# A change to a kernel

A Trainium2 kernel in raw Bass for eight cores. Each change is traced through the code before it is run; then its result is given, and at the end why.

## The inputs

From the reference program:

~~~python
D_MODEL = 1024
BATCH = 16
SEQ = 2048
DEPTH = 2
N_MIXERS = 2
GRID_W = 64
RMS_EPS = 1e-6
GN_EPS = 1e-6
ROPE_THETA = 10000.0
RET_HEADS = 4
RET_QK_DIM = D_MODEL // RET_HEADS
RET_V_DIM = 2 * RET_QK_DIM
RET_CHUNK = 128
RET_QK_W = RET_HEADS * RET_QK_DIM
RET_V_W = RET_HEADS * RET_V_DIM
RET_IN_W = 2 * RET_QK_W + 2 * RET_V_W
ATTN_HEAD_DIM = 128
ATTN_Q_HEADS = D_MODEL // ATTN_HEAD_DIM
ATTN_KV_HEADS = 2
ATTN_GROUP = ATTN_Q_HEADS // ATTN_KV_HEADS
ATTN_IN_W = (ATTN_Q_HEADS + 2 * ATTN_KV_HEADS) * ATTN_HEAD_DIM
Q_BLOCK = 128
D_FF = 4 * D_MODEL
N_RET_LAYERS = (DEPTH + 1) // 2
N_ATTN_LAYERS = DEPTH // 2
kernel_name = "hybrid_retention_gqa_axial_encoder"
def setup_inputs(seed: int = 0) -> dict:
    key = jax.random.key(seed)
    ks = jax.random.split(key, 16)
    f32 = jnp.float32
    def w(k, shape, fan_in):
        return jax.random.normal(k, shape, f32) * (fan_in ** -0.5)
    def gain(k, shape):
        return 1.0 + 0.05 * jax.random.normal(k, shape, f32)
    base = jnp.log(-jnp.log(1.0 - 2.0 ** (-5.0 - jnp.arange(RET_HEADS, dtype=f32))))
    return {
        "x": jax.random.normal(ks[0], (BATCH, SEQ, D_MODEL), f32),
        "norm_mix": gain(ks[1], (DEPTH, D_MODEL)),
        "norm_mlp": gain(ks[2], (DEPTH, D_MODEL)),
        "mlp_w1": w(ks[3], (DEPTH, D_MODEL, D_FF), D_MODEL),
        "mlp_w2": w(ks[4], (DEPTH, D_FF, D_MODEL), D_FF),
        "ret_w_in": w(ks[5], (N_RET_LAYERS, D_MODEL, RET_IN_W), D_MODEL),
        "ret_w_out": w(ks[6], (N_RET_LAYERS, RET_V_W, D_MODEL), RET_V_W),
        "ret_decay_fwd": base[None, :] + 0.05 * jax.random.normal(ks[7], (N_RET_LAYERS, RET_HEADS), f32),
        "ret_decay_bwd": base[None, :] + 0.05 * jax.random.normal(ks[8], (N_RET_LAYERS, RET_HEADS), f32),
        "attn_w_in": w(ks[9], (N_ATTN_LAYERS, D_MODEL, ATTN_IN_W), D_MODEL),
        "attn_w_out": w(ks[10], (N_ATTN_LAYERS, D_MODEL, D_MODEL), D_MODEL),
        "attn_q_norm": gain(ks[11], (N_ATTN_LAYERS, ATTN_HEAD_DIM)),
        "attn_k_norm": gain(ks[12], (N_ATTN_LAYERS, ATTN_HEAD_DIM)),
        "final_norm": gain(ks[13], (D_MODEL,)),
    }
~~~

## The kernel

This version passes the check below. Parts that the changes do not touch are left out, as marked.

~~~python
import contextlib
import numpy as np
import concourse.bass as bass
import concourse.mybir as mybir
from concourse.bass_utils import run_bass_kernel_spmd
F32 = mybir.dt.float32
BF16 = mybir.dt.bfloat16
AF = mybir.ActivationFunctionType
ALU = mybir.AluOpType
AX = mybir.AxisListType
NCORES = 8
D = 1024
SEQ = 2048
NSEQ = 2
KB = 1024
NCT = 2 * 256 + 256 + 256 + 4 + 128
NRING = 6
R0 = 64 * KB
# ... lines 19 to 25 stand in the diff
    return q + o
# ... lines 27 to 47 left out
def build():
    nc = bass.Bass("TRN2", target_bir_lowering=False)
    def din(name, shape):
        return nc.dram_tensor(name, list(shape), F32, kind="ExternalInput").ap()
# ... lines 52 to 67 left out
    yg_d = nc.dram_tensor("yg_scr", [SEQ, 2048], BF16, kind="Internal").ap()
    xn_d = nc.dram_tensor("xn_scr", [SEQ, D], BF16, kind="Internal").ap()
    at_d = nc.dram_tensor("at_scr", [SEQ, 512], F32, kind="Internal").ap()
    with contextlib.ExitStack() as es:
        def zone(name, nbytes):
            return es.enter_context(nc.sbuf_tensor("sb_" + name, [128, nbytes // 4], F32))
# ... lines 74 to 80 left out
        ps = es.enter_context(nc.psum_tensor("psall", [128, 8, 512], F32))
# ... lines 82 to 93 left out
        def M(off, dims, dt):
            return view(Mz, off, dims, dt)
        X = M(0, [16, D], F32)
        uT = view(uTz, 0, [8, SEQ], BF16)
        U = view(Uz, 0, [2, D], BF16)
# ... lines 99 to 101 left out
        ident = view(stz, 0, [128], BF16)
# ... lines 103 to 133 left out
        qT = M(R0, [2, SEQ], BF16)
        kT = M(R0 + 8 * KB, [2, SEQ], BF16)
        vR = M(R0 + 16 * KB, [16, 512], BF16)
        TF = [M(R0 + (32 + 2 * i) * KB, [512], F32) for i in range(7)]
# ... lines 138 to 143 stand in the diff
        CSA = M(R0 + 37 * KB, [2, 8, 64], F32)
        TQA = [M(R0 + 41 * KB, [2, 2, 2, 128], F32), view(Uz, 0, [2, 2, 2, 128], F32)]
        XS = M(R0 + 36 * KB, [2, D], F32)
        UX = M(R0 + 44 * KB, [D], BF16)
        kTa = M(R0, [2, SEQ], BF16)
# ... lines 149 to 152 left out
        ON = M(R0 + 30 * KB, [2, 4, 128], BF16)
# ... lines 154 to 156 left out
        KR = M(R0 + 45312, [2, 2, 2, 128], BF16)
# ... lines 158 to 164 left out
        def P(b):
            return ps[:, b, :]
        def P2(b):
            return ps[:, b:b + 2, :].rearrange("p a b -> p (a b)")
        def Pb(b):
            return ps[:, b, :].bitcast(BF16)
        def sem(name):
            return es.enter_context(nc.semaphore(name))
        p_tr, p_v, p_qk, p_kt, p_sb, p_sf, p_sc, p_y, p_g, p_o, p_h, p_w2, p_kv, p_q, p_s, p_av, p_op = [
            sem("p_" + n) for n in "tr v qk kt sb sf sc y g o h w2 kv q s av op".split()]
        a_rs, a_v, a_kz, a_yn, a_sg, a_gr, a_relu, a_exp, a_kv, a_qsq, a_krs, a_qrs, a_hc, a_lg, a_x, a_lo = [
# ... lines 176 to 179 left out
        g_rope, g_qx, g_yg, g_h, g_k, g_kr, g_q, g_qr, g_at = [
# ... lines 181 to 184 left out
        m_ring = [sem("m_ring%d" % i) for i in range(NRING)]
        m_ringb = [sem("m_ringb%d" % i) for i in range(NRING)]
        m_g = [sem("m_g%d" % i) for i in range(2)]
        m_xs = [sem("m_xs%d" % i) for i in range(8)]
        m_xl = [sem("m_xl%d" % i) for i in range(8)]
        m_out = [sem("m_out%d" % i) for i in range(8)]
        m_yg = [sem("m_yg%d" % i) for i in range(4)]
# ... lines 192 to 203 stand in the diff
        for i, ld in enumerate(loads):
# ... lines 205 to 218 left out
        def n_add(s, k, c):
            return 144 * s + 16 * k + c
        def n_u(s, k, c):
            return 48 * s + 16 * k + c
# ... lines 223 to 228 left out
        def u_ready(e, s, k, c):
            e.wait_ge(m_tu[c % 2], 16 * (n_u(s, k, c) // 2 + 1))
# ... lines 231 to 240 left out
        tile_step = {(u[0], u[1]): unit_step[i] for i, u in enumerate(units) if u[2] == 1}
        def rot_b(c):
            return Bq[c % 2 if c < Q_FIRST else 0]
# ... lines 244 to 250 stand in the diff
                    return e.matmul(out, w, x, start=start, stop=stop, skip_group_check=True)
                return e.matmul(out, w, x, start=start, stop=stop)
            def first_transposes(c):
                b = c % 4
                e.wait_ge(d_u, c + 1)
# ... lines 256 to 347 left out
            def gate(hh, b, i, w):
                c = 2 * b + i
                if c < 2:
                    e.wait_ge(d_rope, 2 * (8 * hh + 7))
                elif c == 2:
                    e.wait_ge(a_kz, 8 * hh + 7)
                else:
                    e.wait_ge(d_gt, 16 * hh + (1 if c == 4 else c - 1))
                for k in range(8):
                    ins = mm(P(bank_gate(c)), uT[:, k, c * 128:(c + 1) * 128], w[:, k, :], k == 0, k == 7)
                ins.then_inc(p_g, 1)
# ... lines 359 to 385 left out
            def retention_head(s, h):
# ... lines 387 to 415 left out
                for b in range(8):
                    if b != 1:
                        gate(hh, b, 0, w)
                    if b == 0:
# ... lines 420 to 426 stand in the diff
                        gate(hh, 1, 0, w)
# ... lines 428 to 440 stand in the diff
                    elif c == 1:
                        e.wait_ge(d_adt, 8 * (4 * s + 4))
# ... lines 443 to 454 stand in the diff
                if q == 0:
                    for c in range(4 * t, 4 * t + 4):
                        u_ready(e, s, 2 * l, c)
                for m in range(8):
                    n = base + 8 * order + m
                    if q == 0 and order == 0 and m < 4:
                        if l == 0:
                            e.wait_ge(d_gt, 16 * (4 * s + 4))
                            e.wait_ge(a_yn, 16 * (4 * s + 4))
                        else:
                            e.wait_ge(a_exp, STEPS * (s + 1))
                    else:
                        e.wait_ge(a_relu, n - 3)
# ... lines 468 to 471 left out
            def mlp_w2(s, l, q):
# ... lines 473 to 476 left out
                for c in range(16):
                    bk = 4 + 2 * (c % 2)
# ... lines 479 to 481 left out
                    if c < 2 and l == 1 and q == 0:
                        e.wait_ge(d_ev, 64 * (s + 1))
                        e.wait_ge(d_oadd, 32 * (s + 1))
                    else:
                        e.wait_ge(d_add, n_add(s, 1 + 4 * l + q, c) - 1)
                    for k in range(8):
                        for hf in range(2):
                            ins = mm(P(bk + hf), h1[:, k, c * 128:(c + 1) * 128], w[k // 4][:, k % 4, hf * 512:(hf + 1) * 512],
                                     k == 0, k == 7)
# ... lines 491 to 496 stand in the diff
                        has_weights(e, ("w1", s, 4 * l + q, i))
# ... lines 498 to 524 stand in the diff
                ins.then_inc(p_kv, 1)
            def q_half(s, c, hf, n):
                w = ring_cols(slot_of[("aq", s, 0, hf)])
                if c == 0 and hf == 0:
                    e.wait_ge(d_add, n_add(s, 4, 15))
# ... lines 530 to 537 left out
            def free_spare(s, n):
# ... lines 539 to 555 stand in the diff
                else:
                    e.wait_ge(d_oadd, 32 * s + 2 * c + hf + 1)
            def out_half(s, c, hf, n):
                if c % 4 == 0 and hf == 0:
                    qb = c // 4
                    e.wait_ge(m_on[0], 16 * (16 * s + 4 * qb + 4))
                    e.wait_ge(m_on[1], 16 * (16 * s + 4 * qb + 4))
                    if c == 0:
# ... lines 564 to 570 stand in the diff
                    w = ring_rows(slot_of[("ao", s, 0, h // 4)])
                    ins = mm(P(bank_of_unit(n)), uT[:, h, c * 128:(c + 1) * 128], w[:, h % 4, hf * 512:(hf + 1) * 512], h == 0, h == 7)
# ... lines 573 to 575 left out
            def spare_work(s):
                for i, (kind, c, hf) in enumerate(units):
# ... lines 578 to 589 stand in the diff
                    if h == 0 and i == 0:
# ... lines 591 to 608 stand in the diff
                    h, i = (n // 8) % 8, n % 8
                    hq = 32 * s + n // 8
                    if n + 2 < STEPS:
# ... lines 612 to 617 stand in the diff
                        e.wait_ge(d_va, 1 + s)
                    for a in range(4):
                        if i == 0 and a % 2 == 0 and n > 0:
                            e.wait_ge(d_ev, 2 * hq - 1 + a // 2)
                        bk, lo = 4 + a // 2, (a % 2) * 130
                        for j in range(2):
                            kt = 2 * i + j
# ... lines 625 to 630 stand in the diff
# ... lines 631 to 634 left out
        def scalar_program(e):
# ... lines 636 to 674 left out
            def retention_head(s, h):
# ... lines 676 to 722 left out
                def sg_second(n, m):
                    e.wait_ge(a_lo, m)
                    return mine(e.activation(SG[n % 4], SG[n % 4], AF.Ln, bias=onev))
                def sg_third(n, m):
                    e.wait_ge(a_lo, m)
                    e.activation(SG[n % 4], SG[n % 4], AF.Exp, scale=-1.0).then_inc(a_sg, 1)
# ... lines 729 to 734 left out
                def normalised(b, i):
# ... lines 736 to 742 left out
                    e.activation(TF[3 + n % 3], P(bank_y(n)), AF.Identity, scale=grs[:, b % 2, i:i + 1],
                                 bias=gnm[:, b % 2, i:i + 1]).then_inc(a_yn, 1)
                for b in range(9):
# ... lines 746 to 758 stand in the diff
# ... lines 759 to 775 left out
            def mlp(s, l):
                for q in range(4):
# ... lines 778 to 792 left out
                    for c in range(16):
# ... lines 794 to 800 left out
                        if q == 3 and l == 1:
# ... lines 802 to 816 stand in the diff
# ... lines 817 to 819 left out
                e.activation(KR[:, (c // 2) % 2, :, :, :], pk, AF.Square)
                e.copy(va[:, c:c + 2, :, 0:128], pv).then_inc(a_kv, 1)
# ... lines 822 to 872 left out
        def vector_program(e):
# ... lines 874 to 955 left out
            def gated(hh, b, i):
                n = 16 * hh + 2 * b + i
                e.wait_ge(a_sg, n + 1)
                e.tensor_tensor(SG[n % 4], P(bank_gate(n)), SG[n % 4], op=ALU.mult).then_inc(d_gt, 1)
            def retention_head(s, h):
# ... lines 961 to 990 left out
# ... lines 991 to 1018 stand in the diff
                n = 32 * (8 * s + 4 * l + q) + 8 * t + m
                e.wait_ge(a_relu, n + 1)
# ... lines 1021 to 1031 left out
            def out_square(s, c):
                k = n_u(s, 2, c)
                e.wait_ge(d_oadd, 32 * s + 2 * c + 2)
                e.wait_ge(m_tu[c % 2], 16 * (k // 2))
                e.scalar_tensor_tensor(U[:, c % 2, :], X[:, c, :], 1.0, X[:, c, :], op0=ALU.mult, op1=ALU.mult,
                                       accum_out=ssn[:, c:c + 1]).then_inc(d_osq, 1)
            def mlp(s, l):
                for q in range(4):
# ... lines 1040 to 1051 stand in the diff
                            scale_u(s, 2, 15, G[:, GS[s][3], :])
# ... lines 1053 to 1055 left out
                    if q == 3 and l == 0:
                        e.wait_ge(d_h, 64 * (2 * s + 1))
                        e.wait_ge(g_h, 64 * (2 * s + 1))
                        if s == 0:
# ... lines 1060 to 1065 stand in the diff
                            kv_sums(s, c - 5)
                        add_tile(s, 1 + 4 * l + q, c, p_w2, 16 * (8 * s + 4 * l + q) + c + 1)
                        if s == 0 and l == 0 and q in (1, 2) and c % 4 == 3:
                            next_x_scale(8 * (q - 1) + 3 + c // 4)
# ... lines 1070 to 1075 stand in the diff
                    e.wait_ge(m_tu[c % 2], 16 * (n_u(s, 1, c) // 2))
                    scale_u(s, 1, c, G[:, GS[s][2], :])
                else:
                    e.wait_ge(a_rs, n_rs(s, 3, c))
# ... lines 1080 to 1086 stand in the diff
                if c > 0:
                    e.wait_ge(g_kr, n)
# ... lines 1089 to 1091 left out
                ins.then_inc(d_kab, 1)
# ... lines 1093 to 1126 left out
            def head_out(s, hq):
# ... lines 1128 to 1133 left out
                if hq >= 2:
                    e.wait_ge(m_on[hq % 2], 16 * (16 * s + hq // 2))
                e.wait_ge(d_lo, m)
                for a in range(2):
                    e.tensor_tensor(on[:, 2 * a:2 * a + 2, :], pv[a][:, :, 0:128],
# ... lines 1139 to 1150 stand in the diff
                        head_out(s, n // 8 - 1)
                    for i in units_at.get(n - 1, ()):
# ... lines 1153 to 1155 left out
                        else:
                            out_add(s, c, hf, 2 * Q_FIRST + i)
                            if hf == 1:
                                out_square(s, c)
# ... lines 1160 to 1168 stand in the diff
            e.tensor_copy(ident, tid).then_inc(d_c, 1)
# ... lines 1170 to 1181 left out
        def gpsimd_program(e):
            issued = [0]
            def load_weights(n=1):
                for _ in range(n):
# ... lines 1186 to 1191 left out
                    if i >= NRING:
                        done, of = last_use(loads[i - NRING])
# ... lines 1194 to 1368 left out
        def sync_program(e):
            def gain(s, i):
                e.dma_start(out=G[:, GS[s][i], :], in_=gains_d[i]).then_inc(m_g[GS[s][i]], 16)
# ... lines 1372 to 1381 left out
            def store_y(hh, h, c):
                n = 16 * hh + c
                e.wait_ge(g_yg, n + 1)
                e.dma_start(out=yg_d[c * 128:(c + 1) * 128, h * 512:(h + 1) * 512], in_=YGN[:, n % 4, :]).then_inc(m_yg[n % 4], 16)
            def load_y(s, c):
                yl = c if c < 4 else 4 + c % 4
# ... lines 1388 to 1390 left out
                    e.wait_ge(p_y, 64 * s + 56)
# ... lines 1392 to 1400 stand in the diff
                if c == 6:
# ... lines 1402 to 1404 left out
                        e.wait_ge(m_yg[i], 16 * (16 * s + 16))
# ... lines 1406 to 1415 stand in the diff
                    for c in range(16):
# ... lines 1417 to 1425 left out
                    if h == 0 and s == 0:
                        gain(s, 1)
            def retention_out(s):
                load_y(s, 4)
# ... lines 1430 to 1437 stand in the diff
                        load_x(s, c + 4)
                    if 4 <= c < 12:
                        load_y(s, c + 4)
                gain(s, 2) if s == 0 else None
            def tables_in(half):
                rows = slice(half * 1024, (half + 1) * 1024)
                if half == 0:
                    e.dma_start(out=QKG.rearrange("p a b -> p (a b)"), in_=qkg_d).then_inc(m_qkg, 16)
# ... lines 1446 to 1453 left out
            def next_x(c):
# ... lines 1455 to 1460 left out
                e.dma_start(out=XS[:, c % 2, :], in_=x_d[1, c * 128:(c + 1) * 128, :]).then_inc(m_xs[c % 2], 16)
            def next_x_out(c):
                e.wait_ge(d_x, c + 1)
                e.dma_start(out=xn_d[c * 128:(c + 1) * 128, :], in_=UX).then_inc(m_ux, 16)
            def next_u(c):
                if c == 0:
# ... lines 1467 to 1475 stand in the diff
                    tables_in(0)
# ... lines 1477 to 1485 left out
                            next_x(c + 2)
# ... lines 1487 to 1500 stand in the diff
                    table_k(s, 2)
                    table_q(s, 0)
# ... lines 1503 to 1515 stand in the diff
                        e.dma_start(out=y_d[s, c * 128:(c + 1) * 128, :], in_=X[:, c, :]).then_inc(m_out[c % 8], 16)
            def table_k(s, c):
                n = 8 * s + c // 2
                if c >= 4:
                    e.wait_ge(d_kab, n - 1)
                elif c == 2:
                    e.wait_ge(d_u, 16 + n_u(s, 0, 15) + 1)
# ... lines 1523 to 1532 left out
            def table_q(s, c):
                if c >= 2:
# ... lines 1535 to 1581 stand in the diff
                if c == 1:
                    gain(0, 0)
                if c == 4:
                    e.wait_ge(m_ring[0], 16)
                if c >= 8:
                    e.wait_ge(d_u, c - 7)
                e.dma_start(out=XS0[:, c % 8, :], in_=x_d[0, c * 128:(c + 1) * 128, :]).then_inc(m_xs[c % 8], 16)
# ... lines 1589 to 1670 left out
~~~

## The check

Each version is built for the chip and then run in the instruction-level simulator with its race detector on. The run must end, and the outputs must be finite and agree with the reference within bounds. A version can fail by a data race, a semaphore race, a deadlock, NaN or inf, wrong values, a read of memory that it has not written, or a refusal by the build. The simulator fills memory that was never written with NaN and refuses most reads of bytes that still belong to an earlier tile.

## Change 1, to the kernel above

~~~diff
--- before.py
+++ after.py
@@ -19,7 +19,7 @@
 STEPS = 256
 Q_FIRST = 4
 def spare(n):
-    return 5 if n % 8 == 0 else 1
+    return (3, 3, 2, 0, 0, 3, 3, 2, 0, 0, 0, 3, 3, 2, 0, 0)[n % 16]
 def spare_units():
     q = [("q", c, hf) for c in range(Q_FIRST, 16) for hf in range(2)]
     o = [("o", c, hf) for c in range(12) for hf in range(2)]
@@ -138,6 +138,8 @@
         SG = [TF[0], TF[1], TF[2], TF[6]]
         YL = [M(i * 4 * KB, [16, 128], BF16) for i in (2, 3, 4, 5)] + [
             M(R0 + i * 4 * KB, [16, 128], BF16) for i in range(4)]
+        YT = [M(R0 + (16 + 4 * i) * KB, [16, 128], BF16) for i in range(2)]
+        XB = [M(R0 + (36 + 2 * i) * KB, [D], BF16) for i in range(4)]
         h1 = M(R0, [8, SEQ], BF16)
         RL = [M(R0 + 32 * KB, [512], F32), M(R0 + 34 * KB, [512], F32)]
         QKG = M(R0 + 36 * KB, [4, 64], F32)
@@ -192,12 +194,13 @@
         m_yl = [sem("m_yl%d" % i) for i in range(8)]
         m_tk = [sem("m_tk%d" % i) for i in range(2)]
         m_atw = [sem("m_atw%d" % i) for i in range(2)]
-        m_tu = [sem("m_tu%d" % i) for i in range(2)]
-        m_xt = [sem("m_xt%d" % i) for i in range(4)]
-        m_kr = [sem("m_kr%d" % i) for i in range(4)]
-        m_qr = [sem("m_qr%d" % i) for i in range(2)]
+        m_tu = [sem("d_tu%d" % i) for i in range(2)]
+        m_xt = [sem("a_xt%d" % i) for i in range(4)]
+        d_kt = [sem("d_kt%d" % i) for i in range(2)]
+        p_tu, p_ty, p_tk, p_tq, p_to, p_tx, d_ty = [sem(n) for n in "p_tu p_ty p_tk p_tq p_to p_tx d_ty".split()]
+        m_qr = [sem("d_tq%d" % i) for i in range(2)]
         m_tq = [sem("m_tq%d" % i) for i in range(2)]
-        m_on = [sem("m_on%d" % i) for i in range(2)]
+        m_on = [sem("d_to%d" % i) for i in range(2)]
         loads = weight_loads()
         slot_of, full_a, full_b = {}, {}, {}
         na, nb = [0] * NRING, [0] * NRING
@@ -244,7 +247,13 @@
         def rot_q(c):
             return QR[c if c < Q_FIRST else c % 2]
         def bank_of_unit(n):
-            return (4, 5, 2, 3)[n % 4] if n < 2 * Q_FIRST else 6 + n % 2
+            return 4 + n % 4 if n < 2 * Q_FIRST else 6
+        def bank_u(k, c):
+            return (2 + c % 2, 2, 7)[k]
+        def bank_k(c):
+            return 3 if c < 12 else 7
+        def bank_q(c):
+            return 6 if c < Q_FIRST else 7
         def tensor_program(e):
             def mm(out, w, x, start, stop, shared=False):
                 if shared:
@@ -420,7 +429,8 @@
                         k_transposes(hh, 1)
                         k_transposes(hh, 0)
                         state_back(hh, 2)
-                    gate(hh, b, 1, w)
+                    if b != 1:
+                        gate(hh, b, 1, w)
                     if b == 0:
                         state_back(hh, 1)
                         scores(hh, 0)
@@ -428,13 +438,89 @@
                     if b < 7:
                         state_forward(hh, b)
                         scores(hh, b + 1)
+                    if b == 1:
+                        gate(hh, 1, 1, w)
                     y_tile(hh, b, 0)
                     y_tile(hh, b, 1)
+            used7 = [None]
+            def take7(done, of):
+                if used7[0]:
+                    e.wait_ge(*used7[0])
+                used7[0] = (done, of)
+            def transpose_u(s, k, c):
+                n = n_u(s, k, c)
+                e.wait_ge(d_u, 16 + n + 1)
+                if k == 2:
+                    take7(m_tu[c % 2], 16 * (n // 2 + 1))
+                elif k == 1 and c > 0:
+                    e.wait_ge(m_tu[(c - 1) % 2], 16 * ((n - 1) // 2 + 1))
+                elif k == 1:
+                    e.wait_ge(a_relu, 128 * (2 * s + 1))
+                elif c >= 2:
+                    e.wait_ge(m_tu[c % 2], 16 * (n // 2))
+                else:
+                    e.wait_ge(a_yn, 16 * (4 * s + 4))
+                for j in range(8):
+                    ins = e.transpose(Pb(bank_u(k, c))[:, j * 128:(j + 1) * 128], U[:, c % 2, j * 128:(j + 1) * 128], ident)
+                ins.then_inc(p_tu, 1)
+            def transpose_y(s, c):
+                yl = c if c < 4 else 4 + c % 4
+                e.wait_ge(m_yl[yl], 16 * (s + 1) if c < 4 else 16 * (3 * s + c // 4))
+                if c > 0:
+                    e.wait_ge(d_ty, 16 * s + c)
+                else:
+                    e.wait_ge(d_gt, 16 * (4 * s + 4))
+                for j in range(16):
+                    ins = e.transpose(Pb(j // 8)[:, (j % 8) * 128:(j % 8 + 1) * 128], YL[yl][:, j, :], ident)
+                ins.then_inc(p_ty, 1)
+            def transpose_k(s, c):
+                n = 8 * s + c // 2
+                e.wait_ge(g_kr, n + 1)
+                if c >= 12:
+                    take7(d_kt[(c // 2) % 2], 16 * (4 * s + c // 4 + 1))
+                    e.wait_ge(d_qab, 32 * s + 2 * Q_FIRST)
+                elif c == 0:
+                    e.wait_ge(a_relu, 128 * (2 * s + 1))
+                else:
+                    e.wait_ge(d_kt[(c // 2 - 1) % 2], 16 * (4 * s + (c - 2) // 4 + 1))
+                for h in range(2):
+                    for j in range(2):
+                        ins = e.transpose(Pb(bank_k(c))[:, (2 * h + j) * 128:(2 * h + j + 1) * 128], KR[:, (c // 2) % 2, j, h, :], ident)
+                ins.then_inc(p_tk, 1)
+            def transpose_q(s, c):
+                e.wait_ge(g_qr, 16 * s + c + 1)
+                if c >= Q_FIRST:
+                    take7(m_qr[c % 2], 16 * (8 * s + c // 2 + 1))
+                elif c == 0:
+                    e.wait_ge(d_qab, 32 * s + 2 * Q_FIRST)
+                else:
+                    e.wait_ge(m_qr[(c - 1) % 2], 16 * (8 * s + (c - 1) // 2 + 1))
+                for h in range(8):
+                    ins = e.transpose(Pb(bank_q(c))[:, h * 128:(h + 1) * 128], rot_q(c)[:, h, :], ident)
+                ins.then_inc(p_tq, 1)
+            def transpose_o(s, hq):
+                e.wait_ge(d_ev, 2 * (32 * s + hq) + 2)
+                take7(m_on[hq % 2], 16 * (16 * s + hq // 2 + 1))
+                for a in range(4):
+                    ins = e.transpose(Pb(7)[:, a * 128:(a + 1) * 128], ON[:, hq % 2, a, :], ident)
+                ins.then_inc(p_to, 1)
+            def transpose_x(c):
+                e.wait_ge(m_xs[4 + c % 4], 16 * (c // 4 + 3))
+                if c >= 2:
+                    e.wait_ge(m_xt[(c - 2) % 4], 16 * ((c - 2) // 4 + 1))
+                else:
+                    e.wait_ge(a_relu, 256)
+                for j in range(8):
+                    ins = e.transpose(Pb(c % 2)[:, j * 128:(j + 1) * 128], XB[c % 4][:, j * 128:(j + 1) * 128], ident)
+                ins.then_inc(p_tx, 1)
             def retention_out(s):
                 for i in range(4):
                     has_weights(e, ("ro", s, 0, i))
                 w = [ring_rows(slot_of[("ro", s, 0, i)]) for i in range(4)]
+                transpose_y(s, 0)
                 for c in range(16):
+                    if c < 15:
+                        transpose_y(s, c + 1)
                     bk = 4 + 2 * (c % 2)
                     if c == 0:
                         e.wait_ge(d_sf, 14 * (4 * s + 4))
@@ -443,12 +529,13 @@
                         e.wait_ge(a_yn, 16 * (4 * s + 4))
                     else:
                         e.wait_ge(d_add, n_add(s, 0, c) - 1)
-                    yl = c if c < 4 else 4 + c % 4
-                    e.wait_ge(m_yl[yl], 16 * (s + 1) if c < 4 else 16 * (3 * s + c // 4))
+                    e.wait_ge(d_ty, 16 * s + c + 1)
                     for k in range(16):
                         for hf in range(2):
-                            ins = mm(P(bk + hf), YL[yl][:, k, :], w[k // 4][:, k % 4, hf * 512:(hf + 1) * 512], k == 0, k == 15)
+                            ins = mm(P(bk + hf), YT[c % 2][:, k, :], w[k // 4][:, k % 4, hf * 512:(hf + 1) * 512], k == 0, k == 15)
                     ins.then_inc(p_o, 1)
+                    if c > 0:
+                        transpose_u(s, 0, c - 1)
             def mlp_w1(s, l, q, t, w):
                 base = 32 * (8 * s + 4 * l + q)
                 order = t
@@ -491,6 +578,12 @@
                     ins.then_inc(p_w2, 1)
                     if l == 0 and q == 3 and c >= 4 and c % 2 == 0:
                         kv_pair(s, c - 4)
+                    if l == 0 and q == 3 and c >= 2:
+                        transpose_u(s, 1, c - 2)
+                    if l == 0 and q == 3 and c >= 6 and c % 2 == 0:
+                        transpose_k(s, c - 6)
+                    if l == 1 and q == 3 and s == 0:
+                        transpose_x(c)
             def mlp(s, l):
                 for q in range(4):
                     for i in range(2):
@@ -498,27 +591,32 @@
                     w = [ring_cols(slot_of[("w1", s, 4 * l + q, i)]) for i in range(2)]
                     for t in range(4):
                         mlp_w1(s, l, q, t, w)
+                        if l == 0 and q == 0 and t == 0:
+                            transpose_u(s, 0, 15)
+                        if l == 1 and q == 0 and t == 1:
+                            for c in (14, 15):
+                                transpose_u(s, 2, c)
                         if l == 1 and q == 0 and t == 0:
                             for c in range(12, 16):
                                 for hf in range(2):
                                     for _ in out_half(s, c, hf, 2 * Q_FIRST + 2 * c + hf):
                                         pass
+                                if c >= 14:
+                                    transpose_u(s, 2, c - 2)
                     mlp_w2(s, l, q)
             def kv_pair(s, c):
                 n = 8 * s + c // 2
                 w = ring_cols(slot_of[("kv", s, 0, 0)])
                 if c == 0:
                     has_weights(e, ("kv", s, 0, 0))
-                b = 2 * ((c // 2) % 2)
+                b = 0
                 u_ready(e, s, 1, c)
                 u_ready(e, s, 1, c + 1)
-                if c < 4:
+                if c < 2:
                     e.wait_ge(a_relu, 128 * (2 * s + 1))
                 else:
-                    e.wait_ge(a_kv, n - 1)
-                    e.wait_ge(d_kab, n - 1)
-                if c == 14:
-                    e.wait_ge(d_qab, 32 * s + 2 * Q_FIRST)
+                    e.wait_ge(a_kv, n)
+                    e.wait_ge(d_kab, n)
                 for j in range(2):
                     for k in range(8):
                         ins = mm(P(b + j), uT[:, k, (c + j) * 128:(c + j + 1) * 128], w[:, k, :], k == 0, k == 7)
@@ -539,17 +637,16 @@
                 if n < 2:
                     return
                 if n < 4:
-                    e.wait_ge(a_kv, 8 * s + 6)
-                    e.wait_ge(d_kab, 8 * s + 6)
+                    e.wait_ge(d_add, n_add(s, 5, 0))
                     return
                 if n < 2 * Q_FIRST:
                     e.wait_ge(a_qsq, 2 * Q_FIRST * s + n - 3)
                     e.wait_ge(d_qab, 32 * s + n - 3)
                     return
-                if n < 2 * Q_FIRST + 2 and n >= 2 * Q_FIRST:
-                    e.wait_ge(d_add, n_add(s, 5, 0))
+                if n == 2 * Q_FIRST:
+                    e.wait_ge(m_qr[1], 16 * (8 * s + 2))
                     return
-                before = n - 2
+                before = n - 1
                 kind, c, hf = units[before - 2 * Q_FIRST]
                 if kind == "q":
                     e.wait_ge(d_qab, 32 * s + 2 * c + hf + 1)
@@ -564,7 +661,7 @@
                         has_weights(e, ("ao", s, 0, 0))
                         has_weights(e, ("ao", s, 0, 1))
                 if c >= 12:
-                    e.wait_ge(d_oadd, 32 * s + 2 * c + hf - 1)
+                    e.wait_ge(d_oadd, 32 * s + 2 * c + hf)
                 else:
                     free_spare(s, n)
                 for h in range(8):
@@ -578,12 +675,21 @@
                     n = 2 * Q_FIRST + i
                     yield from (q_half if kind == "q" else out_half)(s, c, hf, n)
             def attention(s):
+                transpose_u(s, 1, 14)
                 for c in range(Q_FIRST):
                     for hf in range(2):
                         for _ in q_half(s, c, hf, 2 * c + hf):
                             pass
+                    if c == 0:
+                        transpose_u(s, 1, 15)
+                    if c == 1:
+                        transpose_k(s, 10)
                 kv_pair(s, 12)
                 kv_pair(s, 14)
+                for c in range(Q_FIRST):
+                    transpose_q(s, c)
+                transpose_k(s, 12)
+                transpose_k(s, 14)
                 work = spare_work(s)
                 def step_scores(n):
                     qb, h, i = n // 64, (n // 8) % 8, n % 8
@@ -591,18 +697,27 @@
                         e.wait_ge(m_qr[0], 16 * (8 * s + 2 * qb + 2))
                         e.wait_ge(m_qr[1], 16 * (8 * s + 2 * qb + 2))
                     if n < 8:
-                        e.wait_ge(m_kr[2 * (i % 2)], 16 * (4 * s + i // 2 + 1))
-                        e.wait_ge(m_kr[2 * (i % 2) + 1], 16 * (4 * s + i // 2 + 1))
+                        e.wait_ge(d_kt[i % 2], 16 * (4 * s + i // 2 + 1))
                     if n >= 2:
                         e.wait_ge(a_exp, STEPS * s + n - 1)
                     else:
-                        e.wait_ge(a_kv, 8 * s + 7 + n)
-                        e.wait_ge(d_kab, 8 * s + 7 + n)
+                        e.wait_ge(a_kv, 8 * s + 8)
+                        e.wait_ge(d_kab, 8 * s + 8)
+                        e.wait_ge(d_kt[1], 16 * (4 * s + 3))
                     for j in range(2):
                         kt = 2 * i + j
                         ins = mm(P(2 * (n % 2) + j), kTa[:, h // 4, kt * 128:(kt + 1) * 128],
                                  uT[:, h, qb * 512:(qb + 1) * 512], True, True)
                     ins.then_inc(p_s, 1)
+                def transposes_at(n):
+                    if n % 8 == 3 and n > 8:
+                        transpose_o(s, n // 8 - 1)
+                    for c in range(Q_FIRST, 16):
+                        if tile_step["q", c] + 12 == n:
+                            transpose_q(s, c)
+                    for c in range(12):
+                        if tile_step["o", c] + 12 == n or n == STEPS and tile_step["o", c] + 12 > n:
+                            transpose_u(s, 2, c)
                 step_scores(0)
                 step_scores(1)
                 for n in range(STEPS):
@@ -612,6 +727,7 @@
                         step_scores(n + 2)
                     for _ in range(spare(n)):
                         next(work, None)
+                    transposes_at(n)
                     e.wait_ge(a_exp, STEPS * s + n + 1)
                     if n == 0:
                         e.wait_ge(d_qab, 32 * s + 2 * Q_FIRST)
@@ -625,6 +741,8 @@
                             ins = mm(P(bk)[:, lo:lo + 129], PT[:, n % 3, j * 512 + a * 128:j * 512 + (a + 1) * 128],
                                      va[:, kt, h // 4, 0:129], kt == 0 and a % 2 == 0, kt == 15, True)
                     ins.then_inc(p_av, 1)
+                transposes_at(STEPS)
+                transpose_o(s, 31)
             for s in range(NSEQ):
                 for h in range(4):
                     retention_head(s, h)
@@ -746,13 +864,16 @@
                     n = 16 * hh + 2 * b
                     if b < 8:
                         m0 = sg_first(n, b, 0)
+                    if b == 1:
+                        m0 = sg_second(n, m0)
+                        sg_third(n, m0)
                     if b > 0:
                         ms = stat_first(b - 1)
-                    if b < 8:
+                    if b < 8 and b != 1:
                         m0 = sg_second(n, m0)
                     if b > 0:
                         stat_second(b - 1, ms)
-                    if b < 8:
+                    if b < 8 and b != 1:
                         sg_third(n, m0)
                     if b > 0:
                         normalised(b - 1, 0)
@@ -802,15 +923,18 @@
                             if c < 2:
                                 u_free(s, 3, c)
                             norm_sums(c, U[:, c % 2, :], s, 8)
+                            if s == 0:
+                                e.wait_ge(p_tx, c + 1)
+                                e.copy(uT[:, :, c * 128:(c + 1) * 128],
+                                       Pb(c % 2).rearrange("p (a b) -> p a b", a=8)).then_inc(m_xt[c % 4], 16)
             def kv_pair(s, c):
                 n = 8 * s + c // 2
-                b = 2 * ((c // 2) % 2)
+                b = 0
                 pk = ps[:, b:b + 2, 0:256].rearrange("p a (h d) -> p a h d", d=128)
                 pv = ps[:, b:b + 2, 256:512].rearrange("p a (h d) -> p a h d", d=128)
                 e.wait_ge(p_kv, n + 1)
                 if c >= 4:
-                    e.wait_ge(m_kr[2 * ((c // 2) % 2)], 16 * (4 * s + c // 4))
-                    e.wait_ge(m_kr[2 * ((c // 2) % 2) + 1], 16 * (4 * s + c // 4))
+                    e.wait_ge(d_kt[(c // 2) % 2], 16 * (4 * s + c // 4))
                 if c == 0:
                     e.wait_ge(d_va, 1 + s)
                     e.wait_ge(g_h, 64 * (2 * s + 1))
@@ -991,28 +1115,60 @@
                 for b in range(8):
                     if b > 0:
                         y_shift(hh, b - 1)
-                    gated(hh, b, 0)
+                    if b != 1:
+                        gated(hh, b, 0)
                     if b < 7:
                         state_forward(h, hh, b)
                         decayed(h, hh, b + 1)
                     y_stats(hh, b, 0)
                     gated(hh, b, 1)
+                    if b == 0:
+                        gated(hh, 1, 0)
                     y_stats(hh, b, 1)
                 y_shift(hh, 7)
             def first_evict(c):
                 e.wait_ge(p_tr, c + 1)
                 e.tensor_copy(uT[:, :, c * 128:(c + 1) * 128],
                               Pb(c % 4).rearrange("p (a b) -> p a b", a=8)).then_inc(d_ut, 1)
+            def put_u(s, k, c):
+                n = n_u(s, k, c)
+                e.wait_ge(p_tu, n + 1)
+                e.tensor_copy(uT[:, :, c * 128:(c + 1) * 128],
+                              Pb(bank_u(k, c)).rearrange("p (a b) -> p a b", a=8)).then_inc(m_tu[c % 2], 16)
+            def put_y(s, c):
+                e.wait_ge(p_ty, 16 * s + c + 1)
+                if c >= 2:
+                    e.wait_ge(p_o, 16 * s + c - 1)
+                e.tensor_copy(YT[c % 2].rearrange("p (a b) d -> p a (b d)", a=2),
+                              ps[:, 0:2, :].bitcast(BF16)).then_inc(d_ty, 1)
+            def put_k(s, c):
+                e.wait_ge(p_tk, 8 * s + c // 2 + 1)
+                e.tensor_copy(kTa[:, :, c * 128:(c + 2) * 128],
+                              Pb(bank_k(c))[:, 0:512].rearrange("p (a b) -> p a b", a=2)).then_inc(d_kt[(c // 2) % 2], 16)
+            def put_q(s, c):
+                e.wait_ge(p_tq, 16 * s + c + 1)
+                e.tensor_copy(uT[:, :, c * 128:(c + 1) * 128],
+                              Pb(bank_q(c)).rearrange("p (a b) -> p a b", a=8)).then_inc(m_qr[c % 2], 16)
+            def put_o(s, hq):
+                qb, h = hq // 8, hq % 8
+                e.wait_ge(p_to, 32 * s + hq + 1)
+                e.tensor_copy(uT[:, h, qb * 512:(qb + 1) * 512], Pb(7)[:, 0:512]).then_inc(m_on[hq % 2], 16)
             def add_tile(s, k, c, done, of):
                 e.wait_ge(done, of)
                 e.tensor_tensor(X[:, c, :], X[:, c, :], P2(4 + 2 * (c % 2)), op=ALU.add).then_inc(d_add, 1)
             def retention_out(s):
                 g = G[:, 1 - s, :]
                 e.wait_ge(m_g[1 - s], 16 * (1 if s == 0 else 3))
+                put_y(s, 0)
+                put_y(s, 1)
                 for c in range(17):
+                    if c > 1:
+                        put_u(s, 0, c - 2)
                     if c < 16:
                         e.wait_ge(m_xl[c % 8], 16 * (2 * s + c // 8 + 1))
                         add_tile(s, 0, c, p_o, 16 * s + c + 1)
+                    if c + 2 < 16:
+                        put_y(s, c + 2)
                     if c > 0:
                         scale_u(s, 0, c - 1, g)
             def relu_square(s, l, q, t, m):
@@ -1040,12 +1196,19 @@
                     for t in range(4):
                         for m in range(0, 8, 2):
                             relu_square(s, l, q, t, m)
+                        if l == 0 and q == 0 and t == 0:
+                            put_u(s, 0, 15)
+                        if l == 1 and q == 0 and t == 1:
+                            put_u(s, 2, 14)
+                            put_u(s, 2, 15)
                         if s == 0 and l == 0 and 0 <= 8 * (q - 1) + t - 1 < 16:
                             next_x_scale(8 * (q - 1) + t - 1)
                         if l == 1 and q == 0 and t == 0:
                             for c in range(12, 16):
                                 for hf in range(2):
                                     out_add(s, c, hf, 2 * Q_FIRST + 2 * c + hf)
+                                if c >= 14:
+                                    put_u(s, 2, c - 2)
                                 out_square(s, c)
                                 if c > 12:
                                     scale_u(s, 2, c - 1, G[:, GS[s][3], :])
@@ -1060,6 +1223,10 @@
                             e.wait_ge(a_x, 16)
                         e.memset(va[:, :, :, 128:130], 1.0).then_inc(d_va, 1)
                     for c in range(16):
+                        if q == 3 and l == 0 and c >= 3:
+                            put_u(s, 1, c - 3)
+                        if q == 3 and l == 0 and c >= 7 and c % 2 == 1:
+                            put_k(s, c - 7)
                         if q == 3 and l == 0 and c >= 5 and c % 2 == 1:
                             norm_after(s, l, c - 1)
                             kv_products(s, c - 5)
@@ -1070,6 +1237,8 @@
                         if q == 3 and c > 0 and not (l == 0 and c >= 5 and c % 2 == 1):
                             norm_after(s, l, c - 1)
                     if q == 3:
+                        if l == 0:
+                            put_u(s, 1, 13)
                         norm_after(s, l, 15)
             def norm_after(s, l, c):
                 if l == 0:
@@ -1080,7 +1249,7 @@
                     scale(X[:, c, :], X[:, c, :], c, G[:, GS[s][4], :]).then_inc(d_fin, 1)
             def kv_products(s, c):
                 n = 8 * s + c // 2
-                b = 2 * ((c // 2) % 2)
+                b = 0
                 pk = ps[:, b:b + 2, 0:256].rearrange("p a (h d) -> p a h d", d=128)
                 e.wait_ge(a_kv, n + 1)
                 e.wait_ge(m_tk[(c // 2) % 2], 16 * (n // 2 + 1))
@@ -1139,12 +1308,20 @@
                                     rden[:, hq % 2, a, :].unsqueeze(2).to_broadcast([128, 2, 128]),
                                     op=ALU.mult).then_inc(d_ev, 1)
             def attention(s):
+                put_u(s, 1, 14)
+                put_u(s, 1, 15)
                 for c in range(Q_FIRST):
                     for hf in range(2):
                         q_products(s, c, hf, 2 * c + hf)
+                    if c == 1:
+                        put_k(s, 10)
                 for c in (12, 14):
                     kv_products(s, c)
                     kv_sums(s, c)
+                for c in range(Q_FIRST):
+                    put_q(s, c)
+                put_k(s, 12)
+                put_k(s, 14)
                 e.wait_ge(m_g[GS[s][3]], GN[s][3])
                 for n in range(STEPS + 1):
                     if n % 8 == 0 and n > 0:
@@ -1160,9 +1337,22 @@
                     for c in range(12):
                         if tile_step["o", c] + 8 == n:
                             scale_u(s, 2, c, G[:, GS[s][3], :])
+                    if n < STEPS:
+                        if n % 8 == 3 and n > 8:
+                            put_o(s, n // 8 - 1)
+                        for c in range(Q_FIRST, 16):
+                            if tile_step["q", c] + 12 == n:
+                                put_q(s, c)
+                        for c in range(12):
+                            if tile_step["o", c] + 12 == n:
+                                put_u(s, 2, c)
                 for c in range(12):
                     if tile_step["o", c] + 8 > STEPS:
                         scale_u(s, 2, c, G[:, GS[s][3], :])
+                for c in range(12):
+                    if tile_step["o", c] + 12 >= STEPS:
+                        put_u(s, 2, c)
+                put_o(s, 31)
             e.wait_ge(m_id, 16)
             e.memset(epsv, 1e-6)
             e.memset(onev, 1.0)
@@ -1392,9 +1582,9 @@
                 if c == 4:
                     e.wait_ge(p_y, 64 * (s + 1))
                 if c >= 8:
-                    e.wait_ge(p_o, 16 * s + c - 3)
+                    e.wait_ge(p_ty, 16 * s + c - 3)
                 e.wait_ge(m_yg[c % 4], 16 * (4 * (4 * s + 3) + c // 4 + 1))
-                e.dma_start_transpose(out=YL[yl], in_=yg_d[c * 128:(c + 1) * 128, :]).then_inc(m_yl[yl], 16)
+                e.dma_start(out=YL[yl].rearrange("p a b -> p (a b)"), in_=yg_d[c * 128:(c + 1) * 128, :]).then_inc(m_yl[yl], 16)
             def load_x(s, c):
                 if 2 <= c < 6:
                     e.wait_ge(p_o, 16 * s + c - 1)
@@ -1406,10 +1596,6 @@
                 if c >= 8:
                     e.wait_ge(m_xl[c % 8], 16 * (2 * s + 1))
                 e.dma_start(out=X[:, c, :], in_=x_d[s, c * 128:(c + 1) * 128, :]).then_inc(m_xl[c % 8], 16)
-            def transpose_u(s, k, c):
-                n = n_u(s, k, c)
-                e.wait_ge(d_u, 16 + n + 1)
-                e.dma_start_transpose(out=uT[:, :, c * 128:(c + 1) * 128], in_=U[:, c % 2, :]).then_inc(m_tu[c % 2], 16)
             def retention(s):
                 for h in range(4):
                     hh = 4 * s + h
@@ -1430,8 +1616,6 @@
                 for c in range(17):
                     if c < 4:
                         load_x(s, c + 2)
-                    if c > 0:
-                        transpose_u(s, 0, c - 1)
                     if c < 3:
                         load_y(s, c + 5)
                     if 2 <= c < 12:
@@ -1467,9 +1651,8 @@
                     e.wait_ge(p_h, 256)
                     e.wait_ge(m_ux, 16 * 16)
                 if c >= 4:
-                    e.wait_ge(m_xt[c % 4], 16 * (c // 4))
-                e.dma_start_transpose(out=uT[:, :, c * 128:(c + 1) * 128], in_=xn_d[c * 128:(c + 1) * 128, :]
-                                      ).then_inc(m_xt[c % 4], 16)
+                    e.wait_ge(p_tx, c - 3)
+                e.dma_start(out=XB[c % 4], in_=xn_d[c * 128:(c + 1) * 128, :]).then_inc(m_xs[4 + c % 4], 16)
             def mlp(s, l):
                 if s == 0 and l == 0:
                     e.wait_ge(g_yg, 64)
@@ -1487,14 +1670,12 @@
                 elif l == 0:
                     gain(s, 2)
                 else:
-                    for c in range(12, 16):
-                        transpose_u(s, 2, c)
                     gain(s, 4)
                     if s == 0:
                         constants()
                         gain(1, 1)
                 if l == 1 and s == 0:
-                    for c in range(8):
+                    for c in range(4):
                         next_u(c)
                 if l == 0:
                     table_k(s, 0)
@@ -1503,13 +1684,11 @@
                     table_q(s, 1)
                 for c in range(16):
                     if l == 0:
-                        transpose_u(s, 1, c)
                         if c >= 4 and c % 2 == 0:
                             table_k(s, c)
-                            transpose_k(s, c - 4)
                     else:
-                        if s == 0 and c < 8:
-                            next_u(c + 8)
+                        if s == 0 and c < 12:
+                            next_u(c + 4)
                         e.wait_ge(d_fin, 16 * s + c + 1)
                         if c >= 8:
                             out_done(e, s, c - 8)
@@ -1535,47 +1714,13 @@
                     e.wait_ge(d_qab, 32 * s + 2 * c - 2)
                 e.dma_start(out=TQ[:, c % 2, :, :], in_=at_d[c * 128:(c + 1) * 128, 0:256].rearrange("p (a f) -> p a f", a=2)
                             ).then_inc(m_tq[c % 2], 16)
-            def transpose_k(s, c):
-                n = 8 * s + c // 2
-                e.wait_ge(g_kr, n + 1)
-                for j in range(2):
-                    e.dma_start_transpose(out=kTa[:, :, (c + j) * 128:(c + j + 1) * 128],
-                                          in_=KR[:, (c // 2) % 2, j, :, :].rearrange("p h d -> p (h d)")
-                                          ).then_inc(m_kr[2 * ((c // 2) % 2) + j], 16)
-            def transpose_q(s, c):
-                e.wait_ge(g_qr, 16 * s + c + 1)
-                e.wait_ge(p_kv, 8 * s + c // 2 + 1)
-                e.dma_start_transpose(out=uT[:, :, c * 128:(c + 1) * 128],
-                                      in_=rot_q(c).rearrange("p h d -> p (h d)")).then_inc(m_qr[c % 2], 16)
-            def transpose_o(s, hq):
-                qb, h = hq // 8, hq % 8
-                e.wait_ge(d_ev, 2 * (32 * s + hq) + 2)
-                e.dma_start_transpose(out=uT[:, h, qb * 512:(qb + 1) * 512].rearrange("p (a q) -> p a q", a=4),
-                                      in_=ON[:, hq % 2, :, :].rearrange("p a d -> p (a d)")).then_inc(m_on[hq % 2], 16)
             def attention(s):
-                table_q(s, 2)
-                table_q(s, 3)
-                for c in range(Q_FIRST):
-                    transpose_q(s, c)
-                    if c < 2:
-                        table_q(s, c + 4)
-                for c in (12, 14):
-                    transpose_k(s, c)
+                for c in range(2, 6):
+                    table_q(s, c)
+                e.wait_ge(d_kab, 8 * s + 8)
                 gain(s, 3)
-                for n in range(STEPS + 1):
-                    if n % 8 == 0 and n > 0:
-                        transpose_o(s, n // 8 - 1)
-                    for c in range(Q_FIRST, 16):
-                        if tile_step["q", c] + 10 == n:
-                            transpose_q(s, c)
-                            if c + 2 < 16:
-                                table_q(s, c + 2)
-                    for c in range(12):
-                        if tile_step["o", c] + 10 == n:
-                            transpose_u(s, 2, c)
-                for c in range(12):
-                    if tile_step["o", c] + 10 > STEPS:
-                        transpose_u(s, 2, c)
+                for c in range(6, 16):
+                    table_q(s, c)
             e.dma_start(out=tid, in_=ctab_d[:, NCT - 128:NCT]).then_inc(m_id, 16)
             e.dma_start(out=lg, in_=dec_d).then_inc(m_dec, 16)
             for c in range(16):
~~~

### Trace

1. Hunks in order.
   - `spare`: new 16-entry pattern.
   - `YT` at R0+16 and R0+20 KB; `XB` at R0+36..44 KB.
   - Semaphores: `m_kr` becomes `d_kt`; new `p_t*` and `d_ty`.
   - `bank_of_unit`: 4..7, then bank 6. `bank_u` gives 2/3, 2, 7 for k=0, 1, 2; `bank_k` 3/7; `bank_q` 6/7.
   - PE: gate(1,1) moves later; six PE transposes replace the DMA ones, placed in `retention_out`, `mlp_w2`, `mlp`, `attention`.
   - `kv_pair` uses only banks 0,1.
   - ACT: sigmoid order at b=1; the x copies into uT.
   - DVE: gated(1,0) moves earlier; `put_*` evictions.
   - SP: transposes removed, plain loads into `YL` and `XB`.

2. `spare` sums to 24 per 16 steps, against 5+7=12 per 8 before; 256 steps give 384 = 48 units of 8 matmuls, if each yield is one matmul. Units end at n%16 = 2, 7, 13. With `return q + o`, tile q15 ends at 125 and is transposed at 137, before scores for n=192 issue at step 190; q7 ends at 39, transposed at 51, before step 62. The schedule holds.

3. `YT` covers part of `vR`. Does `put_y` overwrite live values? It waits `p_ty`, raised by a PE transpose behind all retention matmuls, and the Trainium skill's TensorE page says matmuls complete in program order. `h1` later covers `YT`, but its writers follow `p_h` of still later matmuls. Closed.

4. `XB` shares bytes with `XS`. `next_u(0)` waits `p_h` 256 and `m_ux` 256, so the next-x staging is over. `m_xs[4..7]` stand at 32 after two startup loads each; `transpose_x(0)` waits 16*(0+3)=48, and slot reuse waits `p_tx, c - 3`. Counts agree.

5. Layouts: eight 128-column bf16 transposes fill 1024 slots, one 2 KiB bank. Sixteen for y fill banks 0,1, read as [128,2,1024] into `YT` viewed alike. `put_k` reads (h,j,128) as [128,2,256], matching `kTa`. Runs are even and aligned, as the PSUM page needs for 2-byte transposes.

6. Gate move: DVE now needs `a_sg` for n=2 before y_stats(0,1). ACT at b=1 runs sg_first, sg_second and sg_third before `stat_first(0)`, so it does not first wait for those statistics. PE issues gate(1,0) during b=0. No cycle.

7. Layer-0 w2 loop, middle trip c=8: PE issues kv_pair(4), transpose_u(1,6), transpose_k(2). kv_pair(4) needs tiles 4,5 (DVE trips 7, 8) and `d_kab` from kv_products(2) at DVE trip 7. transpose_u(1,6) needs norm_after(6) at trip 7. put_u(1,5) at DVE trip 8 needs the PE transpose from trip 7. Last trips: put_u(1,13) precedes norm_after(15); 14 and 15 go through `attention` before `q_products`. No cycle.

8. Bank 7: `take7` makes each transpose wait for the previous eviction. Before w2 reuses banks 6,7 in layer 1, `mlp_w1` at t=3 runs `u_ready` for tiles 12..15, covering the evictions of 14 and 15. Bank 6: n=8 waits `m_qr[1]` 16*(8s+2), which is tile 3, and later units wait for n-1. Closed.

9. k=0 transposes, banks 2 and 3. Within `retention_out`, c=2 waits `m_tu[0]` 16, the eviction of tile 0 from bank 2. Reuse within the group is ordered.

10. What follows in banks 2,3? `mlp_w1` cycles four banks: it waits `a_relu, n - 3`, while its first four matmul groups in layer 1 wait only `a_exp`, which guards the score banks `P(2 * (n % 2) + j)`, 0..3. Its output line is left out, but those waits fit banks 0..3, and w2 holds 4..7.
    For layer 0, q=0, t=0, m<4 the waits are `d_gt` and `a_yn`. PE has just issued transpose_u(0,13) into bank 3 at trip c=14 and transpose_u(0,14) into bank 2 at c=15. Does anything make the w1 writes there wait for put_u(0,13) or put_u(0,14)? `u_ready` at t=0 covers only c=0..3: for c=2 it asks `m_tu[0]` ≥ 32 at s=0, while tile 14 raises it to 128. transpose_u(0,14) waits `m_tu[0]` ≥ 112, tile 12. DVE's read of bank 2 by put_u(0,14) is unordered with the w1 write there.

11. The other side is sharper. `mlp` calls `transpose_u(s, 0, 15)` immediately after `mlp_w1` with t=0. Its bank is 2+15%2=3. Waits at s=0: `d_u` ≥ 16+15+1=32, and through `elif c >= 2`, `m_tu[1]` ≥ 16*(15//2)=112, the eviction of tile 13. Neither depends on ACT's relu reads.
    With m=0..7 over four banks, one of the last four products occupies bank 3: m=7 under the natural `n % 4` mapping. ACT reads it after its `p_h`; PE, without waiting for `a_relu`, writes the tile-15 transpose there.
    Could `d_u` 32 imply that relu? No: DVE's scale_u(0,15) is the end of `retention_out`, before any `relu_square`. Could `m_tu[1]` 112? put_u(0,13) is earlier still. Could the PE queue close it? It orders two PE writes, not a PE write against an ACT read. The matmul at n=7 itself waits only `a_relu` 4.

12. Afterwards, t=1 reaches bank 3 again at n=11, waiting `a_relu` 8: the relu of n=7, not put_u(0,15), which DVE issues after its t=0 squares. `u_ready` at t=1 asks tiles 4..7 only. That DVE read is unordered with the w1 write as well.
    The k=1 branch, by contrast, has `e.wait_ge(a_relu, 128 * (2 * s + 1))` at c=0, the guard that k=0 tile 15 lacks.

13. The PSUM page says two engines on one bank and quadrant at once collide, with no arbitration. All 128 partitions are used here, so quadrants do not separate the accesses.

14. Weighing: the missing order at tile 15 arises in the first sequence, first mlp quarter, on every schedule; the unwaited w1 write over tile 14 comes just before it. Corrupted values would be a consequence, but the race detector should meet the unordered bank access first. No build cycle was found. The remaining doubt is the unseen w1 output line. The forecast is a data race on PSUM banks 2 and 3.

Verdict before the run: it fails with a data race (chance of passing: 6 in 100).

### Result

The version deadlocked.

~~~text
DeadlockException: Deadlock detected!
simulate(): machine quiescent with 5 timeline(s) still parked — deadlock:
  Core 0: DVE waits for PE, PE waits for DVE.
  Core 0: DVE is stuck at I-34417 (EventSemaphore, just before kernel.py:1142): p_ty (Sem241) is 3 and must be >= 4. PE I-3301 (Matmult, kernel.py:474) would add 1, but comes 27 instructions after I-3274, where PE is stuck; 28 more instructions would add to it.
  Core 0: PE is stuck at I-3274 (EventSemaphore, just before kernel.py:464): d_u (Sem135) is 16 and must be >= 17. DVE I-34421 (TensorScalarPtr, kernel.py:1006) would add 1, but comes 4 instructions after I-34417, where DVE is stuck; 95 more instructions would add to it.
  Core 0: ACT is stuck at I-27888 (EventSemaphore, just before kernel.py:779): d_tu0 (Sem232) is 0 and must be >= 16. DVE I-34423 (TensorCopy, kernel.py:1136) would add 16, but comes 6 instructions after I-34417, where DVE is stuck; 47 more instructions would add to it.
  Core 0: SP is stuck at I-41147 (EventSemaphore, just before kernel.py:1598): p_o (Sem109) is 2 and must be >= 3. PE I-3335 (Matmult, kernel.py:261) would add 1, but comes 61 instructions after I-3274, where PE is stuck; 29 more instructions would add to it.
  Core 0: PL is stuck at I-39432 (EventSemaphore, just before kernel.py:1404): p_o (Sem109) is 2 and must be >= 16. PE I-3335 (Matmult, kernel.py:261) would add 1, but comes 61 instructions after I-3274, where PE is stuck; 29 more instructions would add to it.
~~~

## Trying a fix

Core 0 stops in `retention_out`. DVE in trip 1 sits in `put_y(s, 3)`: `p_ty` is 3, 4 is needed. That fourth transpose opens PE trip 2, behind `transpose_u(0, 0)` of trip 1, where PE needs `d_u` 17 and sees 16. The 17th comes from `scale_u(s, 0, 0, g)`, which the change left behind `put_y(s, c + 2)` on DVE. ACT, SP and Pool wait behind these two. A repair can run `scale_u` before `put_y`; this keeps PE's early y transpose. Steps 10 to 12 name unguarded banks 2 and 3, hidden so far: the first w1 products need tiles 13 and 14 evicted, tile 15 needs the eight relus before it and its eviction after it. `transpose_x` of tiles 14 and 15 likely lacks the same guard before the next retention.

~~~diff
--- before.py
+++ after.py
@@ -547,4 +547,6 @@
                     if q == 0 and order == 0 and m < 4:
                         if l == 0:
+                            u_ready(e, s, 0, 13)
+                            u_ready(e, s, 0, 14)
                             e.wait_ge(d_gt, 16 * (4 * s + 4))
                             e.wait_ge(a_yn, 16 * (4 * s + 4))
@@ -585,4 +587,7 @@
                     if l == 1 and q == 3 and s == 0:
                         transpose_x(c)
+                        if c == 15:
+                            e.wait_ge(m_xt[2], 64)
+                            e.wait_ge(m_xt[3], 64)
             def mlp(s, l):
                 for q in range(4):
@@ -593,5 +598,7 @@
                         mlp_w1(s, l, q, t, w)
                         if l == 0 and q == 0 and t == 0:
+                            e.wait_ge(a_relu, 256 * s + 8)
                             transpose_u(s, 0, 15)
+                            u_ready(e, s, 0, 15)
                         if l == 1 and q == 0 and t == 1:
                             for c in (14, 15):
@@ -1168,8 +1175,8 @@
                         e.wait_ge(m_xl[c % 8], 16 * (2 * s + c // 8 + 1))
                         add_tile(s, 0, c, p_o, 16 * s + c + 1)
+                    if c > 0:
+                        scale_u(s, 0, c - 1, g)
                     if c + 2 < 16:
                         put_y(s, c + 2)
-                    if c > 0:
-                        scale_u(s, 0, c - 1, g)
             def relu_square(s, l, q, t, m):
                 n = 32 * (8 * s + 4 * l + q) + 8 * t + m
~~~

With `scale_u` first, DVE trip c needs only products and transposes that PE issues up to trip c before it raises `d_u`; `put_y` then needs PE trip c+1, which is reachable. The added waits rest on DVE and ACT work that asks for no later PE instruction, so they should close no cycle. The risk lies in phases not yet run: left-out waits around the w2 loop, `XB` over other buffers, and bank reuse in attention. Those keep the odds moderate. Chance of passing: 57 in 100.

The patched version failed with a data race.

~~~text
RaceCondition: Single-core race (core 0)
READ(sb_G) without proper synchronization with prior op WRITE(sb_G) that updates m_g1 to 32, but this READ only waited on m_g1 >= 16. The prior op is SDMA packets on HWDGE queue of SP (qSPDynamicHW) engines 0,1,2,3,4,5,6,7,8,9,10,11,12,13,14,15 (#121 on engine 0).
Prior Instruction I-41222 :  SP DMACopy out=[dt.float32@sb_G_set+1024:[[2048, 128], [1, 1024]]] in=[dt.float32@gains_set+262144:[[1024, 128], [1, 1024]]] queue=qSPDynamicHW mode=Copy oob_is_err=True cce_op=AluOpType.bypass single_packet=False ant_dge_precooked=True  update:S[m_g1]+=16
[cut]
~~~

### A second try, on top of the first

The deadlock no longer shows; a race it hid does. The message, cut at its end, says a READ of `sb_G` waited for `m_g1` 16 while SP's DMA raises it to 32. Its offset +1024 is slot 1, and its source offset 262144 is two gain tables of 131072, so it is `gain(s, 2)` at s=0. That slot holds the gain `scale_u(s, 0, c, g)` reads. SP used to reach the load behind the k=0 `transpose_u`, whose last wait was `d_u` 32. The change removed those transposes from SP and the wait with them. The load must wait for tile 15's scale. The k=2 transposes before `gain(s, 4)` and `gain(1, 1)` went the same way: the latter likely refills slot 0, the one k=2 reads. `gain(s, 3)` already follows `d_kab`.

~~~diff
--- before.py
+++ after.py
@@ -1630,4 +1630,5 @@
                     if 4 <= c < 12:
                         load_y(s, c + 4)
+                e.wait_ge(d_u, 16 + n_u(s, 0, 15) + 1)
                 gain(s, 2) if s == 0 else None
             def tables_in(half):
@@ -1678,4 +1679,5 @@
                     gain(s, 2)
                 else:
+                    e.wait_ge(d_u, 16 + n_u(s, 2, 15) + 1)
                     gain(s, 4)
                     if s == 0:
~~~

Both waits restore the order that SP had from its former transposes: every scale that reads the old gain is finished before the slot is refilled. The counts are 32 and 64 at s=0. The gains are needed only by later scales, and no load that DVE needs before those counts stands behind the waits, so no cycle is seen. Left-out aliases of other SP loads, the `XB` path and attention have still not been run. Chance of passing: 60 in 100.

The patched version passed the check.

The check passed; the patched version was not run on a chip. The patch cures both faults. No run tested the `d_u` wait before `gain(s, 4)`, the bank waits or the `m_xt` waits alone, so none is proven. Slots read at k=2, and the need for `m_xt`, were guessed from left-out lines. The wait for tile 15's eviction stands before all of t=1, though only the product that next writes bank 3 needs it. Delaying PE's `transpose_u` by a trip would also break the cycle.

## Why change 1 failed

The deciding rule comes from the code and the message: a queue cannot pass its own wait. The Trainium skill's page on PSUM calls the VectorE queue strict FIFO and has matmuls start in program order, so a chip would hang too. Before the change, SP held the u transposes, so in this loop the wait for `d_u` that goes with them stood on SP and not in front of PE's later work.

The second fault has its own rule: a load that refills a gain slot must be ordered after the last read of the old gain. SP's `transpose_u` calls gave that order only as a side effect.

The trace in hindsight. No step ran `retention_out` on PE against DVE. Step 7 ran only the layer-0 `mlp_w2` loop. Step 9 quoted the bank waits of the k=0 transposes and passed over `e.wait_ge(d_u, 16 + n + 1)`. Step 14's "No build cycle was found" therefore assumed an untested loop. Two DVE trips, written out beside PE's, would have shown it. Step 1 noted that SP lost its transposes, but no step asked what those calls had held back for the later `gain(s, 2)` and `gain(s, 4)` loads.

The bank race of steps 10 to 12 is supported by the printed waits but was masked: the first run stopped before `mlp_w1`. The patched version adds waits for it, and no run had `mlp_w1` without them, so no run showed it. Step 14 was wrong to put this race first: the deadlock lies earlier on every schedule.

To carry over. When transposes move from a DMA queue onto PE with evictions on DVE, write out both queues' order for the first three trips of every pipelined loop. Check that no eviction stands before the instruction that frees the other queue when the transpose it waits for comes after that other queue's wait. Then list what each removed wait also held back on the queue that lost it.
